# A change to a kernel

A Trainium2 kernel in raw Bass. Each change is traced through the code before it is run; then its result is given, and at the end why.

## The inputs

From the reference program:

~~~python
D_MODEL = 1024
BATCH = 1
SEQ = 256
DEPTH = 1
GRID_W = 64
CTX_LEN = 256
MIX_W = D_MODEL
F_GROUPS = 4
F_DIM = D_MODEL // 8
FOURIER_W = F_GROUPS * F_DIM
GDN_HEADS = 4
GDN_DK = D_MODEL // 8
GDN_DV = D_MODEL // 8
QK_W = GDN_HEADS * GDN_DK
V_W = GDN_HEADS * GDN_DV
IN_W = FOURIER_W + 2 * QK_W + 2 * V_W + 4 * GDN_HEADS
SHORT_CONV = 3
CHUNK = 64
D_FF = ((8 * D_MODEL // 3 + 127) // 128) * 128
EPS = 1e-6
DEPTH_2 = 2
N_MIXERS = 2
N_LAYERS_A = (DEPTH_2 + 1) // 2
N_LAYERS_B = DEPTH_2 // 2
PLE_DIM = 256
CONV_A_WIDTH = 3
D_RNN = D_MODEL
LRU_BLOCK = 256
N_LRU_BLOCKS = D_RNN // LRU_BLOCK
CONV_B_WIDTH = 4
RG_C = 8.0
N_GROUPS = 4
EXPERTS_PER_GROUP = 8
N_EXPERTS = N_GROUPS * EXPERTS_PER_GROUP
TOP_K = 2
D_EXPERT = 512
ROUTE_BLOCK = 128
_drawn_inputs = setup_inputs
def setup_inputs(seed=0):
    out = dict(first_inputs(seed))
    for name, value in second_inputs(seed + 1).items():
        if name != "x":
            out[name + "_2"] = value
    return out
def setup_inputs(seed=0):
    import zlib
    import numpy as np
    out = dict(_drawn_inputs(seed))
    spreads = {}
    factors = {'b_rgate_b_2': 59.177,
     'b_igate_b_2': 31.412,
     'b_router_group_2': 5.198,
     'b_router_expert_2': 4.119,
     'norm_ple_2': 3.757,
     'b_ple_gate_2': 31.043}
    for name, (base, spread) in spreads.items():
        noise = np.random.default_rng([zlib.crc32(name.encode()), seed]).standard_normal(out[name].shape)
        drawn = base * np.exp(spread * noise) if base else spread * noise
        out[name] = __import__('jax').numpy.asarray(drawn.astype(out[name].dtype))
    for name, factor in factors.items():
        out[name] = (out[name] * factor).astype(out[name].dtype)
    return out
~~~

## The kernel

This version passes the check below. Parts that the changes do not touch are left out, as marked.

~~~python
import math
import numpy as np
import concourse.bass as bass
from concourse import mybir
F32 = mybir.dt.float32
F32R = mybir.dt.float32r
I32 = mybir.dt.int32
U32 = mybir.dt.uint32
ALU = mybir.AluOpType
ACT = mybir.ActivationFunctionType
AX = mybir.AxisListType.X
P = 128
D = 1024
KT = D // P
SEQ = 256
NH = SEQ // P
# ... lines 17 to 21 left out
EPS = 1e-6
RG_C = 8.0
# ... lines 24 to 38 stand in the diff
    f"{n}_and_others" for n in ("natural_log_exp", "silu", "sigmoid", "gelu_apprx_tanh", "exp", "sqrt"))
BANKS = 4
LOG1P = [1.0 / (2 * i + 1) for i in range(8)]
def layout(items):
    at, out = 0, {}
# ... lines 44 to 47 left out
PARAMS, PARAMS_N = layout([
    ("c", 16), ("b_ada", 48), ("g_pre_mix", 8), ("g_post_mix", 8), ("g_pre_ffn", 8), ("g_post_ffn", 8),
# ... lines 50 to 56 stand in the diff
])
MASKS, MASKS_N = layout([("neg", 2 * P)])
# ... lines 59 to 72 left out
def expert_loads(place):
    return len(range(place, EXPERT_CHUNKS, EXPERT_SLOTS))
# ... lines 75 to 80 stand in the diff
    quad, kind, y = place_of(q)
    n = layer * QUADS + quad + 1
    if kind == 2:
        return "down_mm", 2 * n
    if in_parts(quad, kind) and y < TOGETHER - 1:
        return "part_mm", (2 * layer + kind) * (TOGETHER - 1) + y + 1
    return ("gate_mm", "up_mm")[kind], n
def plan():
    first, n, use, at = {}, 0, {}, 0
# ... lines 90 to 99 left out
    for c, last in enumerate((4, 8, 10, 12, 14)):
# ... lines 101 to 112 left out
    for layer in range(2):
# ... lines 114 to 121 left out
    loads, until, turn = [0] * RING, {}, 0
# ... lines 123 to 125 left out
    for name, count, _ in DENSE:
        moe = name.startswith("moe")
        for c in range(RING if moe else count):
# ... lines 129 to 138 left out
                r, turn = (LOAD_SLOTS - 1, 0)[c], 1
            else:
# ... lines 141 to 147 stand in the diff
                high_slot[n], high_after[n] = r, held_until.get((n, r), until.get(r))
                until[r] = free[n]
# ... lines 150 to 171 left out
SEMAPHORES = [
# ... lines 173 to 177 left out
    "gate_cols", "gc_exp", "kk_mm", "g_rows", "b_rows", "g_diff", "g_masked", "decay", "qd_exp", "att_exp",
    "at_ready", "qk_mm", "att_ready", "solved", "tt_zero", "diag_act", "diag_pool", "scaled_v", "qd_ready",
# ... lines 180 to 186 stand in the diff
    "part_mm", "down_half", "w_high", "w_low", "w_low_dve", "x_high", "prod_ready", "y_ready", "cat_gated", "lru_mul",
] + [f"slot_full{r}" for r in range(RING)] + ["odd_full0", "odd_full1", "spare_full", "halves_full"] + [f"dense_free{b}" for b in range(BANKS)] \
  + [f"ov_{what}{layer}" for layer in range(2) for what in ("full", "gu", "sg", "hh", "t", "ht", "down", "add")]
def build(nc, t):
    S = {name: nc.alloc_semaphore(name) for name in SEMAPHORES}
# ... lines 192 to 194 left out
        at = nc.sbuf_base - 4 * int(np.prod(shape[1:]))
        rounded[tensor.name] = nc.alloc_sbuf_tensor_at(f"{name}_rounded", shape, F32R, offset=at)
        return tensor
    def rv(ap):
        return bass.AP(rounded[ap.tensor.name], ap.offset, ap.ap)
    ring = [both_ways(f"ring{r}", [P, CHUNK]) for r in range(RING)]
    bank = [nc.alloc_psum_tensor(f"bank{b}", [P, 512], F32) for b in range(8)]
    hT = nc.alloc_sbuf_tensor("hT", [P, KT, SEQ], F32)
    xn = both_ways("xn", [P, KT, 2, SEQ])
    params = both_ways("params", [P, PARAMS_N])
# ... lines 205 to 208 left out
    spare = both_ways("spare", [P, CHUNK])
    flag = nc.alloc_sbuf_tensor("flag", [P, 1], I32)
    def par(name, a=0, size=None):
        at, n = PARAMS[name]
        return params[:, at + a:at + (n if size is None else a + size)]
    def con(name):
        at, n = CONSTS[name]
        return consts[:, at:at + n]
    def wk(name, size=None, off=0):
        at, n = WORK[name]
        return work[:, at + off:at + off + (size or n)]
    def flat(at, n):
        assert at + n <= WORK_N
        return work[:, at:at + n]
    ident, ones, strict = con("ident"), con("ones"), con("strict")
# ... lines 224 to 288 left out
    y_low = [sq1[:, 2 * x:2 * x + 2] for x in range(2)]
    weighed, slot_w = flat(5632, 256), flat(7600, 1)
# ... lines 291 to 298 stand in the diff
    rstd_tok = flat(7340, 2)
    rstd_sb = flat(19552, SEQ)
    def rt(at, n):
        return flat(6728 + at, NH * n).rearrange("p (u c) -> p u c", u=NH)
# ... lines 303 to 306 left out
    def ple_y(layer, b):
        if b == 0:
            return flat(6400, 2 * 1208).rearrange("p (k t) -> p k t", k=2)[:, :, 0:SEQ]
        return pT[:, layer] if b == 1 else sq1[:, 2 * b:2 * b + 2]
# ... lines 311 to 315 left out
    th, gi = ([flat(8192 + 1024 * (2 * i + d), 6144).rearrange("p (f k t) -> p f k t", f=6, k=4)[:, 0:5:4] for d in range(2)]
# ... lines 317 to 325 left out
    yh = flat(4096, 2048).rearrange("p (k t) -> p k t", k=KT)
    xh = sq1
# ... lines 328 to 337 stand in the diff
        if r is None:
            before = layer * sum(transfers(x) for x in range(place, EXPERT_CHUNKS, EXPERT_SLOTS))
        else:
            before = ARRIVAL[FIRST[f"moe{layer}"] + r] // 16 - 1
        eng.wait_ge(S[expert_slots[place][1]], 16 * (before + sum(transfers(x) for x in range(place, q + 1, EXPERT_SLOTS))))
    def expert_columns(q, at, n):
        parts = expert_slots[q % EXPERT_SLOTS][0]
        size = CHUNK // len(parts)
        return parts[at // size][:, at % size:at % size + n]
    def arrived(eng, n, half=1):
        if n in HALVED and half == 0:
            eng.wait_ge(S["half_full"], 16 * (HALVED.index(n) + 1))
# ... lines 350 to 360 left out
    def _(sp):
        def load(n, src, size):
            if LOAD_AFTER[n]:
                sem, value = LOAD_AFTER[n]
                sp.wait_ge(S[sem], value)
            sp.dma_start(ring[SLOT[n]][:, 0:size], src).then_inc(S[f"slot_full{SLOT[n]}"], 16)
        sp.dma_start(ctxT, t["ctx"]).then_inc(S["token_load"], 16)
        sp.dma_start(hT[:], t["x"]).then_inc(S["token_load"], 16)
        seen = 0
        for name, count, size in DENSE:
            base = FIRST[name]
            if not name.startswith("moe"):
                if name == "w_out_b":
                    up = t["w_up"][1].rearrange("e (p j) f -> e p (j f)", j=KT)
                    sp.wait_ge(S["dense_full"], USE["in_b"] + 2)
                    sp.dma_start(spare[:].rearrange("p (e c) -> p e c", e=TOGETHER),
                                 up[0:TOGETHER][:, :, 0:CHUNK // 4].rearrange("e p c -> p e c")).then_inc(S["spare_full"], 16)
# ... lines 378 to 385 left out
            def expert(q, only=None):
                quad, kind, y = place_of(q)
                parts, full = expert_slots[q % EXPERT_SLOTS]
                first, size = quad * TOGETHER, CHUNK // len(parts)
                if (quad, kind) == (QUADS - 1, 2) and y > 1:
                    columns = weights[kind][first:first + TOGETHER].rearrange("e p (j n) -> e p j n", j=4)[:, :, 2:4, 512 * (y - 2):512 * (y - 1)]
                    for e in range(TOGETHER):
                        sp.dma_start(expert_columns(q, CHUNK // 4 * e, CHUNK // 4).rearrange("p (j n) -> p j n", j=2), columns[e])\
                            .then_inc(S[full], 16)
                    return
                for x, out in enumerate(parts):
                    if only not in (None, x):
                        continue
                    if in_parts(quad, kind):
                        n = TOGETHER // len(parts)
                        columns = slice(CHUNK // 4 * y, CHUNK // 4 * y + CHUNK // 4)
                        sp.dma_start(out.rearrange("p (e c) -> p e c", e=n),
                                     weights[kind][first + n * x:first + n * x + n][:, :, columns].rearrange("e p c -> p e c")).then_inc(S[full], 16)
                    else:
                        sp.dma_start(out, weights[kind][first + y][:, size * x:size * x + size]).then_inc(S[full], 16)
            def load_embedding():
                sp.wait_ge(*((S["h_ready"], KT), (S["dense_full"], USE["out_b"]))[layer])
                sp.dma_start(ple_w, t["dense"][N_DENSE + layer][:, 0:2 * D]).then_inc(S["ple_w_load"], 16)
            def released_slots(places):
                for p in places:
                    name, value = LOAD_AFTER[base + EXPERT_RINGS[p]]
                    sp.wait_ge(S[name], value)
                    expert(p)
            if layer == 0:
                load_embedding()
# ... lines 416 to 435 stand in the diff
                    sp.wait_ge(S["route_ready"], layer + 1)
                    over = sp.value_load(flag[0:1, 0:1], min_val=0, max_val=1)
                    with sp.If(over > 0):
                        with sp.Fori(0, E) as e:
                            sp.wait_ge(S[f"ov_down{layer}"], e * 4 + 1)
                            for r, w in ((1, gate), (3, up)):
                                sp.dma_start(ring[r][:], w[e]).then_inc(S[f"ov_full{layer}"], 16)
# ... lines 443 to 448 stand in the diff
            n = FIRST[f"ple{layer}"]
            sp.wait_ge(S[LOAD_AFTER[n][0]], LOAD_AFTER[n][1])
            for (a, b), full in zip(parts_of(n), ("half_full", f"slot_full{SLOT[n]}")):
                sp.dma_start(ring[SLOT[n]][:, a:b], t["dense"][seen][:, a:b]).then_inc(S[full], 16)
        for half in range(2):
            part = slice(4 * half, 4 * half + 4)
            sp.wait_ge(S["fin_ready"], half + 1)
            sp.dma_start(t["out"][:, part], yT[:, part]).then_inc(S["out_store"], 16)
        sp.wait_ge(S["out_store"], 32)
    @block.tensor
    def _(pe):
        mm = nc.tensor.matmul
        count = {}
        def signal(ins, name):
            ins.then_inc(S[name], 1)
            count[name] = count.get(name, 0) + 1
            return count[name]
# ... lines 466 to 482 left out
        def dense_split(use, tiles, x, ready=None, n_k=KT, width=512):
# ... lines 484 to 521 left out
        def projection(stage, chunk, uses, x, ready, ahead=None, between=None, step=None, together=0):
            def tiles(b):
                return USE[stage] + b, [(FIRST[chunk] + b // 2, (2 * b + i) % 4) for i in range(2)]
# ... lines 525 to 529 left out
        def sum_squares(tiles=range(KT), squared=sq1):
# ... lines 531 to 698 left out
        for s in range(2):
            for pair in range(2):
                pe.wait_ge(S[("p5_act", "p5_dve")[pair]], s + 1)
# ... lines 702 to 731 left out
        def key_weights(n):
            for d in range(2):
                e, u = 2 * n + d, token_of(n, d)
                pe.wait_ge(S["egk_ready"], EGK_ORDER.index(e) + 1)
# ... lines 736 to 789 left out
        xs = [xnT[:, k] for k in range(KT)]
# ... lines 791 to 794 left out
        def norm_input(tiles=range(KT), squared=sq1):
# ... lines 796 to 809 left out
        w_r = par("w_router").rearrange("p (l k c) -> p l k c", l=2, k=KT)
        def token_sums(tiles):
            for k in tiles:
                if k % 2 == 0:
                    pe.wait_ge(S["sq_ready"], 4 * (count["norms"] + 1) + k // 2 + 1)
                for u in range(NH):
                    last = mm(bank[5][:, u:u + 1], sq1[:, k, P * u:P * u + P], ones[:, 0:1], start=k == u == 0,
                              stop=k == KT - 1 and u == 1)
            if tiles[-1] == KT - 1:
                signal(last, "ss_ready")
                count["norms"] += 1
# ... lines 821 to 827 stand in the diff
        def routing_ahead(layer):
            token_sums(early)
            router(layer, early)
# ... lines 831 to 840 stand in the diff
                released(pe, moe.last_use[layer] - 3 + m)
                for i in range(4):
                    last = nc.tensor.transpose(bank[m][:, P * i:P * i + P],
# ... lines 844 to 872 stand in the diff
                    out = bank[2 + k // 4][:, P * (k % 4):P * (k % 4) + P]
                    for u in range(NH):
                        last = mm(out, xtok[:, u, k], rv(oneh[:, u].rearrange("p x s -> p (x s)")).bitcast(F32),
                                  start=u == 0, stop=u == NH - 1)
                return last
            def gather(i):
                pe.wait_ge(S["onehot"], done + i + 1)
                gathered().then_inc(S["gather_mm"], 1)
            def overflow(over):
                with pe.If(over > 0):
# ... lines 883 to 906 left out
                    pe.wait_ge(S[f"ov_add{layer}"], 6 * E + 1)
                    gathered().then_inc(S[f"ov_gu{layer}"], 1)
                    pe.wait_ge(S[f"ov_add{layer}"], 6 * E + 2)
                    nc.tensor.nop()
            def scatter(i, parts=range(4)):
                pe.wait_ge(S["y_low"], done + layer + i + 1)
                pe.wait_ge(S["chosen"], done + i + 1)
                for q in parts:
# ... lines 915 to 922 left out
                    for x in range(2):
                        at = P * (2 * q + x) % 512
                        rest = y_low[q // 2][:, at // SEQ, at % SEQ:at % SEQ + P]
                        mm(b[:, SEQ * x:SEQ * x + SEQ], rv(y_high[q // 2][:, at:at + P]), rv(chosen), start=True, stop=False)
                        last = mm(b[:, SEQ * x:SEQ * x + SEQ], rv(rest), rv(chosen), start=False, stop=True)
# ... lines 928 to 935 stand in the diff
                return slice(SLOTS * y, SLOTS * y + SLOTS)
            def up_or_gate(i, kind, out, sem):
                first, parts = (3 * i + kind) * TOGETHER, in_parts(i, kind)
                for k in range(KT):
                    if parts and k % 2 == 0:
# ... lines 941 to 950 left out
            def down(i, half, j):
                first, parts = (3 * i + 2) * TOGETHER, in_parts(i, 2)
# ... lines 953 to 967 left out
            for i in range(QUADS):
                pe.wait_ge(S["xg_act"], done + i + 1)
                pe.wait_ge(S["xg_dve"], done + i + 1)
                if i == QUADS - 1:
# ... lines 972 to 977 stand in the diff
                    gather(i + 1)
                if i:
# ... lines 980 to 986 stand in the diff
                if i:
# ... lines 988 to 990 left out
                for u in range(NH):
# ... lines 992 to 1039 left out
        moe.last_use = [USE["out_a"] + 3, USE["out_b"] + 3]
# ... lines 1041 to 1090 left out
    def bc(ap, shape):
        for _ in range(len(shape) - len(ap.shape)):
            ap = ap.unsqueeze(len(ap.shape))
        return ap.to_broadcast(shape)
    @block.scalar
    def _(act):
        count = {}
        def signal(ins, name):
            ins.then_inc(S[name], 1)
            count[name] = count.get(name, 0) + 1
            return count[name]
        def after(ins):
            act.wait_ge(S["act_step"], signal(ins, "act_step"))
        def free(ins, use):
            ins.then_inc(S[f"dense_free{use % BANKS}"], 1)
        def full(use):
            act.wait_ge(S["dense_full"], use + 1)
# ... lines 1108 to 1112 left out
        def squares(src, waits, out=sq1, sums=bank[4][:, 0:SEQ], rstd=bank[5][:, 0:SEQ]):
            functions(LN_EXP)
            for i, (sem, value) in enumerate(waits):
# ... lines 1116 to 1135 left out
        def scaled_input(at=None, out=xh):
# ... lines 1137 to 1155 left out
        act.dma_start(params[:], t["params"]).then_inc(S["param_load"], 16)
# ... lines 1157 to 1165 left out
        for i in range(4):
            pair = slice(2 * i, 2 * i + 2)
# ... lines 1168 to 1201 left out
        signal(act.activation(gtmp[1], gtmp[1], ACT.Exp, scale=-1.0), "ab_act")
# ... lines 1203 to 1334 left out
        for i in range(4):
# ... lines 1336 to 1338 left out
            pair = slice(2 * i, 2 * i + 2)
# ... lines 1340 to 1344 left out
        act.activation(rstd_sq, rstd_sb, ACT.Exp, scale=-1.0)
        signal(act.activation(rstd_sb, rstd_sb, ACT.Exp, scale=-0.5), "rstd_ready")
# ... lines 1347 to 1358 left out
        released(act, USE["in_a"] + 11)
        high(yh[:, 6:8], yT[:, 6:8])
# ... lines 1361 to 1395 stand in the diff
                if i == QUADS - 1:
                    with act.If(over > 0):
                        with act.Fori(0, E) as e:
                            for u in range(NH):
                                act.wait_ge(S[f"ov_gu{layer}"], e * 4 + (u * 2 + 2))
                                act.activation(sg, bank[0][:], ACT.Silu).then_inc(S[f"ov_sg{layer}"], 1)
                                act.wait_ge(S[f"ov_t{layer}"], e * 2 + u + 1)
                                act.activation(hidT, bank[4][:], ACT.Copy).then_inc(S[f"ov_ht{layer}"], 1)
# ... lines 1404 to 1409 stand in the diff
                    act.wait_ge(S["gather_mm"], done + i + 2)
                    act.activation(xg[:, 0:4], bank[2][:], ACT.Copy).then_inc(S["xg_act"], 1)
                act.wait_ge(S["t_mm"], done + i + 1)
                act.activation(hidT, bank[4][:], ACT.Copy).then_inc(S["ht_sb"], 1)
                act.wait_ge(S["pwt_mm"], done + i + 1)
                act.activation(weighed, bank[4][:, 0:SEQ], ACT.Identity, accum_out=slot_w).then_inc(S["slot_w"], 1)
                act.wait_ge(S["slot_w"], done + i + 1)
                for half in range(2):
                    act.wait_ge(S["down_mm"], 2 * (done + i) + half + 1)
                    act.activation(rv(y_high[half]), bank[6 + half][:], ACT.Identity, scale=slot_w).then_inc(S["y_high"], 1)
# ... lines 1420 to 1425 left out
        def ple(layer):
# ... lines 1427 to 1432 left out
            for b in range(4):
# ... lines 1434 to 1438 left out
                pair = slice(2 * b, 2 * b + 2)
# ... lines 1440 to 1456 left out
        signal(act.activation(nlt[1], nlt[1], ACT.Exp, scale=-1.0), "lru_exp")
# ... lines 1458 to 1469 left out
        for half in range(2):
# ... lines 1471 to 1491 left out
            for b in range(2):
                pair = slice(4 * half + 2 * b, 4 * half + 2 * b + 2)
# ... lines 1494 to 1502 left out
    def _(pool):
        pool.memset(wk("S", KT * 32), 0.0).then_inc(S["zeroed"], 1)
        n_split = [0]
        def split_low(chunks):
            for _ in range(chunks):
                n = SPLITS[n_split[0]]
                for i, (a, b) in enumerate(parts_of(n)):
# ... lines 1510 to 1513 left out
                    pool.tensor_tensor(rv(w), w, rv(high_store[HIGH_SLOT[n]][:, a:b]), ALU.subtract).then_inc(S["w_low"], 1)
# ... lines 1515 to 1523 left out
        for e in range(8):
# ... lines 1525 to 1529 left out
            pool.tensor_tensor(x, x, heads(neg[:, 0]), (ALU.add, ALU.subtract)[d]).then_inc(S["g_masked"], 1)
# ... lines 1531 to 1559 left out
        for e in range(6):
            d, u = e % 2, token_of(e // 2, e % 2)
            pool.tensor_tensor(kd[:, e], ktok[:, u], bc(kdc[:, d, u], shape), ALU.mult).then_inc(S["kd_ready"], 1)
        for e in EGK_ORDER:
            d, u = e % 2, token_of(e // 2, e % 2)
            pool.tensor_tensor(egk[d][:, u], ktok[:, u], bc(begc[:, d, u], shape), ALU.mult).then_inc(S["egk_ready"], 1)
# ... lines 1566 to 1571 stand in the diff
                    pool.wait_ge(S["pwt_mm"], done + i)
                for u in range(NH):
                    last = pool.tensor_tensor(onehw[:, u], rv(oneh[:, u]),
                                              bc(wgt[:, u, TOGETHER * i:TOGETHER * i + TOGETHER], [P, TOGETHER, SLOTS]), ALU.mult)
# ... lines 1576 to 1578 left out
    def _(dve):
        v = nc.vector
        count = {}
        def signal(ins, name):
            ins.then_inc(S[name], 1)
            count[name] = count.get(name, 0) + 1
            return count[name]
        def after(ins):
            dve.wait_ge(S["dve_step"], signal(ins, "dve_step"))
        def free(ins, use):
            ins.then_inc(S[f"dense_free{use % BANKS}"], 1)
        def full(use):
            dve.wait_ge(S["dense_full"], use + 1)
            return bank[use % BANKS]
# ... lines 1593 to 1601 left out
        def weights_low(n, halves=(0, 1)):
            for half in halves:
# ... lines 1604 to 1608 left out
                v.tensor_tensor(rv(w), w, rv(high_store[HIGH_SLOT[n]][:, a:b]), ALU.subtract).then_inc(S["w_low_dve"], 1)
# ... lines 1610 to 1898 left out
        for j in range(KT):
# ... lines 1900 to 1906 left out
            if j % 2:
                n = USE["in_a"] + 3 * (j // 2) + 2
                x = full(n)
                pair = slice((j - 1) % 4, (j - 1) % 4 + 2)
# ... lines 1911 to 1920 left out
        def add_output(stage, layer):
            for b in range(4):
                n = USE[stage] + b
                x = full(n)
                pair = slice(2 * b, 2 * b + 2)
                free(v.tensor_tensor(hT[:, pair], hT[:, pair], x[:].rearrange("p (k t) -> p k t", k=2), ALU.add), n)
                released(dve, n)
                for k in (2 * b, 2 * b + 1):
                    signal(v.tensor_scalar(xnT[:, k], hT[:, k], par("norm_ffn", 8 * layer + k, 1), None, ALU.mult), "xn_ready")
# ... lines 1930 to 1982 stand in the diff
            after(v.tensor_tensor(rt(196, 1), rt(194, 1), rt(62, 1), ALU.mult))
            after(v.tensor_tensor(rt(198, 1), rt(196, 1), rt(190, 1), ALU.mult))
# ... lines 1985 to 2001 stand in the diff
            def take():
                gathered(4).then_inc(S["xg_dve"], 1)
            def overflow(over):
                with dve.If(over > 0):
                    dve.wait_ge(S["onehot_w"], done + QUADS)
                    dve.wait_ge(S["xg_act"], done + QUADS)
                    v.memset(rt(604, 1), 0.0).then_inc(S[f"ov_down{layer}"], 1)
                    with dve.Fori(0, E) as e:
                        dve.wait_ge(S[f"ov_full{layer}"], e * 48 + 48)
                        for u in range(NH):
                            v.memset(rv(oneh[:, 1 - u]).bitcast(F32), 0.0)
                            v.tensor_copy(rv(oneh[:, u]), ident.rearrange("p (x s) -> p x s", x=TOGETHER)).then_inc(S[f"ov_add{layer}"], 1)
# ... lines 2014 to 2028 left out
                    dve.wait_ge(S[f"ov_add{layer}"], 6 * E)
                    select(QUADS - 1, f"ov_add{layer}")
                    dve.wait_ge(S[f"ov_gu{layer}"], 4 * E + 1)
# ... lines 2032 to 2034 left out
            def add(i, parts=range(4)):
                if done + i:
                    dve.wait_ge(S["scat_add"], 4 * (done + i))
                for q in parts:
                    dve.wait_ge(S["scat_mm"], 4 * (done + i) + q + 1)
                    pair = slice(2 * q, 2 * q + 2)
# ... lines 2041 to 2044 left out
            dve.wait_ge(S["route_ready"], layer + 1)
            over = dve.value_load(flag[0:1, 0:1], min_val=0, max_val=1)
            for i in range(QUADS):
# ... lines 2048 to 2063 left out
                v.tensor_scalar(rv(chosen), weighed, 0.0, None, ALU.is_gt).then_inc(S["chosen"], 1)
# ... lines 2065 to 2073 left out
        def ple(layer):
# ... lines 2075 to 2085 left out
            for b in range(4):
                n = USE[f"ple{layer}"] + b
                x = full(n)
                pair = slice(2 * b, 2 * b + 2)
                g = gsb[:, pair]
                free(v.tensor_tensor(g, x[:].rearrange("p (k t) -> p k t", k=2), rstd_sb.unsqueeze(1).to_broadcast([P, 2, SEQ]), ALU.mult), n)
                dve.wait_ge(S["gate_ready"], 8 * layer + b + 1)
# ... lines 2093 to 2145 left out
        def scans(j):
# ... lines 2147 to 2151 left out
            dve.wait_ge(S["gate_ready"], 4 + j // 2 + 1)
# ... lines 2153 to 2184 left out
def tiles(w):
    k, n = w.shape
    return np.ascontiguousarray(w.reshape(k // P, P, n).transpose(1, 0, 2))
def columns(v):
    v = v.reshape(-1, P)
    return np.ascontiguousarray(v.T)
def constants():
# ... lines 2192 to 2195 left out
    parts = {
# ... lines 2197 to 2210 left out
def kernel(**inputs):
# ... lines 2212 to 2215 left out
    each = lambda v: np.broadcast_to(v.reshape(1, -1), (P, v.size))
    w_in, conv = a["w_in"][0], a["w_qkv_conv"][0]
    both = np.stack([a["c"][0], a["c_ctx"]], 1)
    parts = {
        "c": tiles(both), "b_ada": columns(a["b_ada"]), "g_pre_mix": columns(a["g_pre_mix"]),
        "g_post_mix": columns(a["g_post_mix"]), "g_pre_ffn": columns(a["g_pre_ffn"]),
        "g_post_ffn": columns(a["g_post_ffn"]), "w_ab": tiles(w_in[:, 2560:]),
        "conv": conv.reshape(3, 12, P).transpose(2, 1, 0), "a_log": each(a["a_log"]), "dt_bias": each(a["dt_bias"]),
        "g_gdn": columns(a["g_gdn"]), "w_dwc": a["w_dwc"].reshape(9, FT, P).transpose(2, 1, 0),
        "norm_mix": columns(a["norm_mix_2"]), "conv_a": a["conv_a_2"].reshape(3, KT, P).transpose(2, 1, 0),
        "conv_b": a["conv_b_2"].reshape(4, KT, P).transpose(2, 1, 0), "conv_bias": columns(a["conv_bias_b_2"]),
# ... lines 2227 to 2237 stand in the diff
        return [tiles(w[:, n:n + width]).reshape(P, -1) for n in range(0, w.shape[1], width)]
    def tile_order(w, order):
        return np.concatenate([w[:, P * i:P * i + P] for i in order], 1)
# ... lines 2241 to 2269 left out
~~~

## The check

Each version is built for the chip and then run in the instruction-level simulator with its race detector on. The run must end, and the outputs must be finite and agree with the reference within bounds. A version can fail by a data race, a semaphore race, a deadlock, NaN or inf, wrong values, a read of memory that it has not written, or a refusal by the build. The simulator fills memory that was never written with NaN and refuses most reads of bytes that still belong to an earlier tile.

## Change 1, to the kernel above

~~~diff
--- before.py
+++ after.py
@@ -24,15 +24,17 @@
 N_GROUPS = 4
 PER_GROUP = 8
 E = N_GROUPS * PER_GROUP
+LOGITS = 8 + E
 DE = 512
 SLOTS = 32
 TOGETHER = P // SLOTS
 QUADS = E // TOGETHER
 EXPERT_CHUNKS = 3 * E
+EMBEDS = 5
 RING = 6
 LOAD_SLOTS = 4
 EXPERT_SLOTS = 10
-EXPERT_RINGS = (0, 1, None, None, None, None, 2, 4, 3, 5)
+EXPERT_RINGS = (0, 1, None, None, None, 5, 2, 4, 3, None)
 CHUNK = 4096
 NEG = -1e30
 LN_EXP, SILU, SIGMOID, GELU, EXP, SQRT = (
@@ -50,7 +52,7 @@
     ("w_ab", KT * 16), ("conv", 12 * 3), ("a_log", 8), ("dt_bias", 8), ("g_gdn", 1), ("w_dwc", FT * 9),
     ("norm_mix", 16), ("conv_a", 8 * 3), ("conv_b", 8 * 4), ("conv_bias", 8), ("b_rg", 16), ("b_ig", 16),
     ("lam", 16), ("norm_ffn", 16), ("norm_ple", 16), ("b_ple", 16), ("norm_final", 8),
-    ("w_router", 2 * KT * 36), ("b_router", 2 * 36),
+    ("w_router", 2 * KT * LOGITS), ("b_router", 2 * LOGITS),
 ])
 CONSTS, CONSTS_N = layout([
     ("ident", P), ("upper", P), ("lower", P), ("strict", P), ("ones", P), ("sel", P), ("iota", SLOTS), ("iota1", SLOTS), ("eps", 1),
@@ -75,6 +77,8 @@
 def place_of(q):
     quad, at = divmod(q, 3 * TOGETHER)
     return quad, *divmod(at, TOGETHER)
+def transfers_of(q, parts=1):
+    return TOGETHER if q >= EXPERT_CHUNKS - 2 else parts
 def in_parts(quad, kind):
     return quad == QUADS - 1 if kind == 2 else quad == 0
 def consumed_by(layer, q):
@@ -141,7 +145,7 @@
                 r, turn = turn % LOAD_SLOTS, turn + 1
             until[r] = held_until.get((n, r), until.get(r))
             slot[n], arrival[n], load_after[n] = r, 16 * (loads[r] + 1), until.get(r)
-            loads[r] += expert_loads(EXPERT_RINGS.index(r)) if moe else 1
+            loads[r] += sum(transfers_of(q) for q in range(EXPERT_RINGS.index(r), EXPERT_CHUNKS, EXPERT_SLOTS)) if moe else 1
             until[r] = free[n]
             if name in SPLIT and n not in whole:
                 r = LOAD_SLOTS + len(splits) % 2
@@ -180,7 +184,7 @@
     "kd_ready", "egk_ready", "p5_mm", "p5_act", "p5_dve", "p5x_mm", "p5x_act", "p5x_dve", "p6_mm", "p6_act", "p6_dve",
     "p6x_mm", "tt_act", "tt_dve", "w_mm", "w_sb", "vn_mm", "vn_sb", "o_mm", "ds_mm", "s_ready",
     "o_sq", "o_ss", "o_rstd", "cat_ready", "conv_ready", "ffn_silu", "c_sb",
-    "tok_mm", "tok_sb", "gate_ready", "mask_ready", "lg_mm", "lg_sb", "lg_cols", "route_dve", "route_act", "rank_mm", "route_ready",
+    "tok_mm", "tok_sb", "gate_ready", "mask_ready", "lg_mm", "route_dve", "route_act", "rank_mm", "route_ready",
     "onehot", "onehot_w", "gather_mm", "xg_act", "xg_dve", "gate_mm", "up_mm", "sg_sb", "hh_sb", "t_mm", "ht_sb",
     "down_mm", "y_high", "y_low", "pwt_mm", "chosen", "slot_w", "scat_mm", "scat_add",
     "ple_w_load", "half_full", "ple_mm", "ple_sb", "emb_ready", "lru_log", "lru_r", "lru_exp", "lru_var", "lru_sqrt", "fin_ready",
@@ -291,8 +295,7 @@
     chosen = flat(7344, 256)
     oneh = flat(5888, 256).rearrange("p (u x s) -> p u x s", u=NH, x=TOGETHER)
     onehw = flat(6144, 256).rearrange("p (u x s) -> p u x s", u=NH, x=TOGETHER)
-    lgT = flat(6400, 256)
-    lg = flat(6656, 72).rearrange("p (u c) -> p u c", u=NH)
+    lg = flat(6656, NH * LOGITS).rearrange("p (u c) -> p u c", u=NH)
     rankm = flat(7928, NH * E).rearrange("p (u e) -> p u e", u=NH)
     wgt = flat(7996, NH * E).rearrange("p (u e) -> p u e", u=NH)
     wov = flat(8064, NH * E).rearrange("p (u e) -> p u e", u=NH)
@@ -328,10 +331,10 @@
     ov_y = [flat(8192 + 512 * x, 512) for x in range(2)]
     odd = [flat(8192 + CHUNK * x, CHUNK) for x in range(2)]
     halves = [xnT.rearrange("p k t -> p (k t)"), ple_w]
-    others = {2: ([odd[0]], "odd_full0"), 3: ([odd[1]], "odd_full1"), 4: ([spare[:]], "spare_full"), 5: (halves, "halves_full")}
+    others = {2: ([odd[0]], "odd_full0"), 3: ([odd[1]], "odd_full1"), 4: ([spare[:]], "spare_full"), 9: (halves, "halves_full")}
     expert_slots = [([ring[r][:]], f"slot_full{r}") if r is not None else others[p] for p, r in enumerate(EXPERT_RINGS)]
     def transfers(q):
-        return TOGETHER if q >= EXPERT_CHUNKS - 2 else len(expert_slots[q % EXPERT_SLOTS][0])
+        return transfers_of(q, len(expert_slots[q % EXPERT_SLOTS][0]))
     def expert_arrived(eng, layer, q):
         place = q % EXPERT_SLOTS
         r = EXPERT_RINGS[place]
@@ -416,20 +419,18 @@
                 sp.wait_ge(S["h_ready"], 2 * KT)
                 for q in (2, 3, 4):
                     expert(q)
-                released_slots((0, 1, 6, 7, 8, 9))
+                released_slots((0, 1, 6, 7, 8, 5))
             else:
                 released_slots((0, 1))
                 load_embedding()
-                released_slots((8, 9))
+                released_slots((8, 5))
                 sp.wait_ge(S["lru_mul"], 4)
                 expert(2)
                 sp.wait_ge(S["lru_mul"], KT)
                 expert(3)
                 released_slots((6, 7))
             sp.wait_ge(S["tok_mm"], 4 * (layer + 1))
-            expert(5, 0)
-            sp.wait_ge(S["ple_mm"], 4 * (layer + 1))
-            expert(5, 1)
+            expert(9, 0)
             by_tile = t["w_down"][layer].rearrange("e (j p) f -> e p j f", p=P)
             for q in range(EXPERT_SLOTS, EXPERT_CHUNKS):
                 if place_of(q) == (QUADS - 1, 0, 0):
@@ -443,6 +444,9 @@
                             sp.dma_start(ring[5][:].rearrange("p (j f) -> p j f", j=4), by_tile[e]).then_inc(S[f"ov_full{layer}"], 16)
                         sp.wait_ge(S[f"ov_down{layer}"], 4 * E + 1)
                         sp.nop()
+                if q == EXPERT_SLOTS + TOGETHER:
+                    sp.wait_ge(S["ple_mm"], EMBEDS * (layer + 1))
+                    expert(9, 1)
                 name, value = consumed_by(layer, q - EXPERT_SLOTS)
                 sp.wait_ge(S[name], value)
                 expert(q)
@@ -821,7 +825,9 @@
         def router(layer, tiles):
             for k in tiles:
                 pe.wait_ge(S["xn_ready"], KT * n_normed[0] + k + 1)
-                last = mm(bank[7][0:36, 0:SEQ], w_r[:, layer, k], xs[k], start=k == 0, stop=k == KT - 1)
+                for u in range(NH):
+                    last = mm(bank[6][:, LOGITS * u:LOGITS * u + LOGITS], xs[k][:, P * u:P * u + P], w_r[:, layer, k],
+                              start=k == u == 0, stop=k == KT - 1 and u == 1)
             if tiles[-1] == KT - 1:
                 signal(last, "lg_mm")
                 n_normed[0] += 1
@@ -831,10 +837,10 @@
         projection("out_a", "w_out_a", 4, [[x[:, k] for k in range(KT)] for x in (yh, yT)], ("y_ready", 1),
                    lambda: routing_ahead(0))
         def moe(layer):
-            def embedded(b, n):
-                for i in range(2):
+            def embedded(n, *columns):
+                for i, j in enumerate(columns):
                     for k in range(2):
-                        at = D * k + P * (2 * b + i)
+                        at = D * k + P * j
                         last = mm(bank[n][:, SEQ * i:SEQ * i + SEQ], ple_w[:, at:at + P], pT[:, layer, k], start=k == 0, stop=k == 1)
                 signal(last, "ple_mm")
             def tokens(m):
@@ -844,29 +850,20 @@
                                                xnT[:, 4 * (m % 2) + i, P * (m // 2):P * (m // 2) + P], ident)
                 signal(last, "tok_mm")
             router(layer, (4, 5))
-            tokens(0)
             token_sums(late)
             router(layer, (6, 7))
-            tokens(1)
-            pe.wait_ge(S["lg_sb"], layer + 1)
-            for u in range(NH):
-                last = nc.tensor.transpose(bank[6][:, 36 * u:36 * u + 36], lgT[0:36, P * u:P * u + P], ident[0:36, 0:36])
-            signal(last, "lg_cols")
-            tokens(2)
-            tokens(3)
+            for m in range(4):
+                tokens(m)
             pe.wait_ge(S["mask_load"], 32)
             pe.wait_ge(S["ple_w_load"], 16 * (layer + 1))
-            embedded(2, 4)
-            embedded(0, 7)
+            embedded(4, 4)
             pe.wait_ge(S["mask_ready"], layer + 1)
             m0, m1 = rt(240, E)[:, 0], rt(240, E)[:, 1]
             mm(bank[5][:, 0:E], strict, m0, start=True, stop=True)
             mm(bank[5][:, E:2 * E], ones, m0, start=True, stop=False)
-            mm(bank[5][:, E:2 * E], strict, m1, start=False, stop=True)
-            mm(bank[5][:, 2 * E:3 * E], ones, m0, start=True, stop=False)
-            signal(mm(bank[5][:, 2 * E:3 * E], ones, m1, start=False, stop=True), "rank_mm")
-            pe.wait_ge(S["tok_sb"], 4 * layer + 1)
-            embedded(3, 0)
+            signal(mm(bank[5][:, E:2 * E], strict, m1, start=False, stop=True), "rank_mm")
+            mm(bank[7][:, 0:E], ones, m0, start=True, stop=False)
+            signal(mm(bank[7][:, 0:E], ones, m1, start=False, stop=True), "rank_mm")
             done = layer * QUADS
             def gathered():
                 for k in range(KT):
@@ -928,8 +925,7 @@
                     last.then_inc(S["scat_mm"], 1)
             pe.wait_ge(S["tok_sb"], 4 * (layer + 1))
             gather(0)
-            embedded(1, 6)
-            pe.wait_ge(S["ple_sb"], 4 * layer + 3)
+            embedded(6, 5)
             pe.wait_ge(S["route_ready"], layer + 1)
             over = pe.value_load(flag[0:1, 0:1], min_val=0, max_val=1)
             def slots(y):
@@ -972,6 +968,11 @@
                     overflow(over)
                 up_or_gate(i, 0, bank[0], "gate_mm")
                 up_or_gate(i, 1, bank[1], "up_mm")
+                if i == 0:
+                    pe.wait_ge(S["ple_sb"], EMBEDS * layer + 2)
+                    embedded(7, 0, 1)
+                    embedded(4, 6, 7)
+                    embedded(6, 2, 3)
                 if i < QUADS - 1:
                     if i > 1:
                         pe.wait_ge(S["scat_add"], 4 * (done + i - 1))
@@ -980,7 +981,7 @@
                     pe.wait_ge(S["chosen"], done + i)
                 pe.wait_ge(S["hh_sb"], done + i + 1)
                 if i == 0:
-                    pe.wait_ge(S["ple_sb"], 4 * layer + 4)
+                    pe.wait_ge(S["ple_sb"], EMBEDS * (layer + 1))
                 for j in range(4):
                     ins = nc.tensor.transpose(bank[4][:, P * j:P * j + P], hh[:, j:DE:4], ident)
                 ins.then_inc(S["t_mm"], 1)
@@ -1361,35 +1362,29 @@
         split_next()
         def moe(layer):
             squares(hT, uses_free(USE[("out_a", "out_b")[layer]]), sums=bank[5][:, 0:NH], rstd=rstd_tok)
-            def embedded(b, n):
-                act.wait_ge(S["ple_mm"], 4 * layer + (2, 0, 3, 1).index(b) + 1)
-                signal(act.activation(ple_y(layer, b), bank[n][:].rearrange("p (k t) -> p k t", k=2), ACT.Copy), "ple_sb")
-            act.wait_ge(S["lg_mm"], layer + 1)
-            signal(act.activation(lgT[0:36, :], bank[7][0:36, 0:SEQ], ACT.Copy), "lg_sb")
+            def embedded(nth, n, *columns):
+                act.wait_ge(S["ple_mm"], EMBEDS * layer + nth)
+                a, e = columns[0], columns[-1] + 1
+                signal(act.activation(ple_y(layer, a // 2)[:, a % 2:a % 2 + e - a],
+                                      bank[n][:, 0:SEQ * (e - a)].rearrange("p (k t) -> p k t", k=e - a), ACT.Copy), "ple_sb")
             act.wait_ge(S["rstd_ready"], count["rstd_ready"])
             def tokens(m):
                 act.wait_ge(S["tok_mm"], 4 * layer + m + 1)
                 x = bank[m][:].rearrange("p (f k) -> p k f", k=KT)
                 part = (slice(None), m // 2, slice(None), slice(64 * (m % 2), 64 * (m % 2) + 64))
                 signal(act.activation(xtok[part], x, ACT.Identity, scale=rstd_tok[:, m // 2:m // 2 + 1]), "tok_sb")
-            tokens(0)
-            act.wait_ge(S["route_dve"], 2 * layer + 1)
+            for m in range(4):
+                tokens(m)
+            act.wait_ge(S["route_dve"], layer + 1)
             for u in range(NH):
-                last = act.activation(rt(52, 4)[:, u], lg[:, u, 0:4], ACT.Exp, bias=rt(50, 1)[:, u], accum_out=rt(60, 1)[:, u])
-            signal(last, "route_act")
-            tokens(1)
-            tokens(2)
-            act.wait_ge(S["route_dve"], 2 * layer + 2)
+                act.activation(rt(52, 4)[:, u], lg[:, u, 0:4], ACT.Exp, bias=rt(50, 1)[:, u], accum_out=rt(60, 1)[:, u])
             signal(act.activation(rt(190, 1), rt(188, 1), ACT.Exp), "route_act")
-            tokens(3)
-            embedded(2, 4)
-            embedded(0, 7)
-            embedded(3, 0)
+            embedded(1, 4, 4)
             done = layer * QUADS
             functions(SILU)
             act.wait_ge(S["gather_mm"], done + 1)
             act.activation(xg[:, 0:4], bank[2][:], ACT.Copy).then_inc(S["xg_act"], 1)
-            embedded(1, 6)
+            embedded(2, 6, 5)
             act.wait_ge(S["route_ready"], layer + 1)
             over = act.value_load(flag[0:1, 0:1], min_val=0, max_val=1)
             for i in range(QUADS):
@@ -1404,6 +1399,10 @@
                         act.nop()
                 act.wait_ge(S["gate_mm"], done + i + 1)
                 act.activation(sg, bank[0][:], ACT.Silu).then_inc(S["sg_sb"], 1)
+                if i == 0:
+                    embedded(3, 7, 0, 1)
+                    embedded(4, 4, 6, 7)
+                    embedded(5, 6, 2, 3)
                 if i == QUADS - 1:
                     functions(LN_EXP)
                 if i < QUADS - 1:
@@ -1566,6 +1565,7 @@
         split_low(2 + 11 + 8 + 6 + 2)
         for layer in range(2):
             done = layer * QUADS
+            pool.wait_ge(S["route_ready"], layer + 1)
             for i in range(QUADS):
                 pool.wait_ge(S["onehot"], done + i + 1)
                 if done + i:
@@ -1930,53 +1930,53 @@
         add_output("out_a", 0)
         def moe(layer):
             done = layer * QUADS
-            after(v.memset(rt(0, 8), -3e38))
             iota, iota1 = con("iota"), con("iota1")
             roots()
-            dve.wait_ge(S["lg_cols"], layer + 1)
-            g8, gm, gi, oneg, let, les, em, ei = (rt(a, n) for a, n in (
-                (0, 8), (16, 8), (32, 8), (64, 4), (72, 32), (136, 8), (152, 8), (168, 8)))
-            bias = par("b_router", 36 * layer, 36)
+            dve.wait_ge(S["lg_mm"], layer + 1)
+            gm, gi, other, les, em, ei = (rt(a, n) for a, n in ((16, 8), (32, 8), (72, E), (432, E), (152, 8), (168, 8)))
+            bias = par("b_router", LOGITS * layer, LOGITS)
             for u in range(NH):
-                v.scalar_tensor_tensor(g8[:, u, 0:N_GROUPS], bank[6][:, 36 * u:36 * u + N_GROUPS], rstd_tok[:, u:u + 1],
-                                       bias[:, 0:N_GROUPS], ALU.mult, ALU.add)
-            for u in range(NH):
-                last = v.scalar_tensor_tensor(lg[:, u], bank[6][:, 36 * u:36 * u + 36], rstd_tok[:, u:u + 1], bias,
+                last = v.scalar_tensor_tensor(lg[:, u], bank[6][:, LOGITS * u:LOGITS * u + LOGITS], rstd_tok[:, u:u + 1], bias,
                                               ALU.mult, ALU.add)
             after(last)
             for u in range(NH):
-                last = v.max(gm[:, u], g8[:, u])
+                last = v.max(gm[:, u], lg[:, u, 0:8])
             after(last)
-            signal(v.tensor_scalar(rt(50, 1), gm[:, :, 0:1], -1.0, None, ALU.mult), "route_dve")
             for u in range(NH):
-                last = v.max_index(gi[:, u].bitcast(U32), gm[:, u], g8[:, u])
+                last = v.max_index(gi[:, u].bitcast(U32), gm[:, u], lg[:, u, 0:8])
             after(last)
-            first_group = gi.bitcast(U32)[:, :, 0:1]
-            after(v.tensor_tensor(oneg, iota[:, 0:N_GROUPS].unsqueeze(1).to_broadcast([P, NH, N_GROUPS]),
-                                  first_group.to_broadcast([P, NH, N_GROUPS]), ALU.is_equal))
-            for u in range(NH):
-                last = v.tensor_tensor(let[:, u].rearrange("p (e g) -> p e g", g=N_GROUPS),
-                                       lg[:, u, N_GROUPS:].rearrange("p (g e) -> p e g", g=N_GROUPS),
-                                       oneg[:, u].unsqueeze(1).to_broadcast([P, PER_GROUP, N_GROUPS]), ALU.mult)
-            after(last)
-            after(v.reduce_sum(les, let.rearrange("p u (e g) -> p u e g", g=N_GROUPS), axis=AX))
+            by_group = [P, NH, N_GROUPS, PER_GROUP]
+            after(v.tensor_tensor(other.rearrange("p u (g e) -> p u g e", g=N_GROUPS),
+                                  iota[:, 0:N_GROUPS].unsqueeze(1).unsqueeze(3).to_broadcast(by_group),
+                                  gi.bitcast(U32)[:, :, 0:1].unsqueeze(3).to_broadcast(by_group), ALU.not_equal))
+            after(v.scalar_tensor_tensor(les, other, NEG, lg[:, :, 8:], ALU.mult, ALU.add))
             for u in range(NH):
                 last = v.max(em[:, u], les[:, u])
             after(last)
-            signal(v.tensor_tensor(rt(188, 1), em[:, :, 1:2], em[:, :, 0:1], ALU.subtract), "route_dve")
             for u in range(NH):
                 last = v.max_index(ei[:, u].bitcast(U32), em[:, u], les[:, u])
             after(last)
-            picked = rt(200, 2)
-            after(v.scalar_tensor_tensor(picked, first_group.to_broadcast([P, NH, 2]), float(PER_GROUP),
-                                         ei.bitcast(U32)[:, :, 0:2], ALU.mult, ALU.add))
             m1, m2, m12 = rt(304, E), rt(368, E), rt(240, E)
-            for i, m in enumerate((m1, m2)):
-                last = v.tensor_tensor(m, iota[:, 0:E].unsqueeze(1).to_broadcast([P, NH, E]),
-                                       picked[:, :, i:i + 1].to_broadcast([P, NH, E]), ALU.is_equal)
-            after(last)
+            pair = [P, 2, NH, E]
+            after(v.tensor_tensor(flat(6728 + 304, 2 * NH * E).rearrange("p (i u e) -> p i u e", i=2, u=NH),
+                                  iota.unsqueeze(1).unsqueeze(1).to_broadcast(pair),
+                                  ei.bitcast(U32)[:, :, 0:2].rearrange("p u i -> p i u").unsqueeze(3).to_broadcast(pair), ALU.is_equal))
             signal(v.tensor_tensor(m12, m1, m2, ALU.add), "mask_ready")
-            dve.wait_ge(S["route_act"], 2 * layer + 2)
+            v.tensor_scalar(rt(50, 1), gm[:, :, 0:1], -1.0, None, ALU.mult)
+            signal(v.tensor_tensor(rt(188, 1), em[:, :, 1:2], em[:, :, 0:1], ALU.subtract), "route_dve")
+            dve.wait_ge(S["mask_ready"], layer + 1)
+            dve.wait_ge(S["rank_mm"], 2 * layer + 1)
+            ranks = bank[5][:, 0:2 * E].rearrange("p (u e) -> p u e", u=NH)
+            after(v.scalar_tensor_tensor(rankm, ranks, 1.0, m12, ALU.add, ALU.mult))
+            def select(i, name="onehot"):
+                for u in range(NH):
+                    last = v.tensor_tensor(rv(oneh[:, u]), iota1.unsqueeze(1).to_broadcast([P, TOGETHER, SLOTS]),
+                                           bc(rankm[:, u, TOGETHER * i:TOGETHER * i + TOGETHER], [P, TOGETHER, SLOTS]), ALU.is_equal)
+                last.then_inc(S[name], 1)
+            select(0)
+            dve.wait_ge(S["rank_mm"], 2 * layer + 2)
+            after(v.reduce_max(rt(496, 1)[:, 0], bank[7][:, 0:E], axis=AX))
+            dve.wait_ge(S["route_act"], layer + 1)
             v.reciprocal(rt(62, 1), rt(60, 1))
             after(v.tensor_scalar(rt(192, 1), rt(190, 1), 1.0, None, ALU.add))
             after(v.reciprocal(rt(194, 1), rt(192, 1)))
@@ -1985,17 +1985,7 @@
             v.tensor_tensor(m1, m1, rt(196, 1).to_broadcast([P, NH, E]), ALU.mult)
             after(v.tensor_tensor(m2, m2, rt(198, 1).to_broadcast([P, NH, E]), ALU.mult))
             after(v.tensor_tensor(wgt, m1, m2, ALU.add))
-            dve.wait_ge(S["rank_mm"], layer + 1)
-            ranks = bank[5][:, 0:2 * E].rearrange("p (u e) -> p u e", u=NH)
-            after(v.scalar_tensor_tensor(rankm, ranks, 1.0, m12, ALU.add, ALU.mult))
-            def select(i, name="onehot"):
-                for u in range(NH):
-                    last = v.tensor_tensor(rv(oneh[:, u]), iota1.unsqueeze(1).to_broadcast([P, TOGETHER, SLOTS]),
-                                           bc(rankm[:, u, TOGETHER * i:TOGETHER * i + TOGETHER], [P, TOGETHER, SLOTS]), ALU.is_equal)
-                last.then_inc(S[name], 1)
-            select(0)
-            after(v.reduce_max(rt(496, 1)[:, 0], bank[5][:, 2 * E:3 * E], axis=AX))
-            after(v.scalar_tensor_tensor(wov, rankm, float(SLOTS + 1), wgt, ALU.is_ge, ALU.mult))
+            v.scalar_tensor_tensor(wov, rankm, float(SLOTS + 1), wgt, ALU.is_ge, ALU.mult)
             signal(v.tensor_scalar(flag[:], rt(496, 1)[:, 0], float(SLOTS), None, ALU.is_gt), "route_ready")
             def gathered(k):
                 return v.tensor_copy(xg[:, k:k + 4], bank[2 + k // 4][:].rearrange("p (k s) -> p k s", k=4))
@@ -2227,11 +2217,11 @@
         "b_rg": columns(a["b_rgate_b_2"]), "b_ig": columns(a["b_igate_b_2"]), "lam": columns(a["lam_b_2"]),
         "norm_ffn": columns(a["norm_ffn_2"]), "norm_ple": columns(a["norm_ple_2"]), "b_ple": columns(a["b_ple_gate_2"]),
         "norm_final": columns(a["norm_final_2"]),
-        "w_router": np.stack([tiles(np.concatenate([a["w_router_group_2"][l], a["w_router_expert_2"][l]], 1))
+        "w_router": np.stack([tiles(np.concatenate([a["w_router_group_2"][l], np.zeros((D, 8 - N_GROUPS)), a["w_router_expert_2"][l]], 1))
                               for l in range(2)], 1),
-        "b_router": each(np.concatenate([a["b_router_group_2"], a["b_router_expert_2"]], 1)),
+        "b_router": each(np.concatenate([a["b_router_group_2"], np.full((2, 8 - N_GROUPS), NEG), a["b_router_expert_2"]], 1)),
     }
-    params = np.concatenate([parts[n].reshape(P, -1) for n in PARAMS], 1)
+    params = np.concatenate([parts[n].reshape(P, -1) for n in PARAMS], 1).astype(np.float32)
     assert params.shape == (P, PARAMS_N) and consts.shape == (P, CONSTS_N) and masks.shape == (P, MASKS_N)
     dft["w_f"] = a["w_fourier"][0].transpose(1, 0, 2).reshape(P, -1)
     def chunks(w, width=512):
~~~

### Trace

1. Inventory in diff order.
- Constants: `LOGITS`=40, `EMBEDS`=5. Ring 5 moves from place 9 to place 5, and `halves` moves from place 5 to place 9.
- Params: the router fields grow from 576+72 to 640+80 floats.
- `transfers_of` feeds `loads`. `lg_sb` and `lg_cols` go.
- `lgT` goes; `lg` becomes 80 floats at 6656.
- SP: release order changes; `expert(9,0)` follows `tok_mm`, and `expert(9,1)` comes at q=14.
- PE: router into bank 6 as [tokens, 40]; rank sums in banks 5 and 7; five embeds through banks 4, 6, 7, 4, 6.
- ACT: tokens first, one `route_dve` wait, five copies.
- Pool: a wait on `route_ready`.
- DVE: group masking, two rank waits, early `select(0)`.
- Host: padded router weights and bias, float32 cast.

2. SBUF growth is 72 floats, 288 bytes. Named tensors: rings 98304, spare 16384, hT 8192, xn 16384, and work at least 79232 (`flat(19552, SEQ)`). Params with 22 `FT` tiles are 1379 floats, 5516 bytes. Visible constants take 3332. That is about 227.3 kB against 229376 bytes of active partition. WORK_N and lines 205 to 208 are left out, so the sum is a lower bound and the space question stays a residual risk.

3. Does `lg` collide with `rt`? `lg` covers 6656..6736 and `rt` starts at 6728. The old `rt(0, 8)` is gone; the first used field is `rt(16, 8)` at 6744. `other` is 72..136, `em` 152..168, `ei` 168..184, m12 240..304, m1 304..368, m2 368..432, `les` 432..496, and the maximum sits at 496. These are disjoint. `ple_y` 0 holds 6400..6656 and 7608..7864, clear of `lg`, `slot_w` at 7600 and `rankm` at 7928.

4. Router accumulation. `start=k == u == 0` fires once in bank 6. The Trainium skill's PSUM page says that first matmul clears the whole bank's bits, so u=1, k=0 overwrites and later k accumulate. Columns 0:40 and 40:80 are disjoint. The operands are [128 features, 128 tokens] and [128, 40], giving [128, 40], which is legal. Printed PE work between the early and late router calls uses banks 0-3 and 5. Bank 6's last reader before `out_a` is in left-out lines.

5. Is bank 6 reused before DVE reads it? `embedded(6, 5)` follows PE's `mask_ready` wait, and `mask_ready` is raised after the `after(last)` on `lg`. Ordered.

6. Values. Padding logits are 0·rstd + NEG, so the eight-wide `max` never puts them first, and Exp reads only 0:4. `other` is 1 outside the chosen group, so `les` is about -1e30 there and the plain logit inside. Index 8g+e is the global expert, replacing `picked`. For the mask, output order i,u,e has strides 64,32,1 over 7032..7160, exactly m1 then m2. The index operand has strides 1,8,0. Three free dimensions fit the 3-D patterns of a tensor-tensor instruction. Host layout [P,2,8,40] matches the rearrange, and the float64 zeros are cast back.

7. DVE and ACT handshakes. `rt(50)` is written just before the signalled `rt(188)`; the queue is FIFO, so `route_dve` = layer+1 covers both. ACT's two accumulating Exps precede the signalled `rt(190)` on its FIFO. DVE waits `route_act` before reading `rt(60)`. m12 is guarded by DVE's own `mask_ready` wait. `wov` lacks an `after`, but DVE later waits `route_ready`, signalled behind it.

8. Did removing `lg_cols` lose the guard on `rstd_tok`? Formerly it implied ACT had passed its squares. `roots()` still stands in front, and its body is left out. ACT's counterpart waits `rstd_ready`. No printed line shows a failure.

9. Rank counts: two increments per layer, waits 2·layer+1 and +2. The first covers both bank 5 groups, the second bank 7. While DVE reads bank 5, PE writes bank 7: different banks. `embedded(7, 0, 1)` comes after PE's `route_ready` wait, which follows `reduce_max` of bank 7.

10. Does early `select(0)` let Pool read `wgt` too soon? `onehot` now precedes `wgt`. Pool's `pool.wait_ge(S["route_ready"], layer + 1)` is raised after `wgt`, which closes it.

11. Embeds, layer 0. PE raises `ple_mm` 1 (column 4, bank 4) and 2 (column 5, bank 6). ACT copies both into `ple_y` 2 at 0:1 and 1:2, giving `ple_sb`=2. PE waits 2 before reusing banks 4 and 6, so both copies are finished. Columns 2,3 overwrite `pT`, which every embed reads; that copy waits `ple_mm` 5, after the last reader. Transposes into bank 4 wait `ple_sb` 5, also protecting banks 6 and 7 for down. Layer 1 uses 7 and 10 consistently.

12. Can SP deadlock at q=14? It has waited only for chunks 0..3, the gate parts. It then waits `ple_mm` 5, which PE raises after gate and up of quad 0. Those need q=0..7, all loaded beforehand. PE's `ple_sb` 2 needs only gather 0 and ACT copies. Chunk 9 is first needed by down, later. No cycle.

13. Place 9 holds 9,19,...,89: nine chunks of two transfers. It never meets `in_parts`, and 512-column pieces do not cross 2048. Place 5 holds 5..95: nine single transfers plus four for q=95, 13 in all. `transfers_of` gives 13 in `loads`, so layer 1's `before` is right. q=95 writes four 1024-column quarters of ring 5. The `free` entry for ring 5 is in left-out lines; `EXPERT_RINGS.index` style suggests it follows, but that is unconfirmed.

14. Half reloads. `expert(9,0)` overwrites xnT after all `tok_mm`, which PE issues after the router. `expert(9,1)` overwrites `ple_w` after `ple_mm` 5. The wait is for 32, so both DMAs must finish.

15. Weighing: no printed line fails. The riskiest access is Pool's read of `wgt` after the earlier select, closed by its `route_ready` wait. Next is the `pT` overwrite, closed by `ple_mm` 5. Unseen items are SBUF total, bank 6's earlier user, `roots()` and `free`. The forecast is a pass.

Verdict before the run: it passes the check (chance of passing: 80 in 100).

### Result

The version passed the check. It also gave the right result on a Trainium2 chip.

## Why change 1 passed

A near version failed with a data race:

~~~text
RaceCondition: Single-core race (core 0)
READ(ring5) without proper synchronization with prior op WRITE(ring5) that updates slot_full5 to 256, but this READ only waited on slot_full5 >= 240. The prior op is SDMA packets on HWDGE queue of SP (qSPDynamicHW) engines 0,1,2,3,4,5,6,7,8,9,10,11,12,13,14,15 (#189 on engine 0).
Prior Instruction I-453 :  SP DMACopy wait:S[part_mm]>=11 out=[dt.float32@ring5_set:[[4096, 128], [1, 4096]]] in=[dt.float32@in_w_gate_set+20447232:[[4096, 128], [1, 4096]]] queue=qSPDynamicHW mode=Copy oob_is_err=True cce_op=AluOpType.bypass single_packet=False ant_dge_precooked=True  update:S[slot_full5]+=16
[cut]
~~~

From that version to this one:

~~~diff
--- before.py
+++ after.py
@@ -78,4 +78,6 @@
     quad, at = divmod(q, 3 * TOGETHER)
     return quad, *divmod(at, TOGETHER)
+def transfers_of(q, parts=1):
+    return TOGETHER if q >= EXPERT_CHUNKS - 2 else parts
 def in_parts(quad, kind):
     return quad == QUADS - 1 if kind == 2 else quad == 0
@@ -144,5 +146,5 @@
             until[r] = held_until.get((n, r), until.get(r))
             slot[n], arrival[n], load_after[n] = r, 16 * (loads[r] + 1), until.get(r)
-            loads[r] += expert_loads(EXPERT_RINGS.index(r)) if moe else 1
+            loads[r] += sum(transfers_of(q) for q in range(EXPERT_RINGS.index(r), EXPERT_CHUNKS, EXPERT_SLOTS)) if moe else 1
             until[r] = free[n]
             if name in SPLIT and n not in whole:
@@ -333,5 +335,5 @@
     expert_slots = [([ring[r][:]], f"slot_full{r}") if r is not None else others[p] for p, r in enumerate(EXPERT_RINGS)]
     def transfers(q):
-        return TOGETHER if q >= EXPERT_CHUNKS - 2 else len(expert_slots[q % EXPERT_SLOTS][0])
+        return transfers_of(q, len(expert_slots[q % EXPERT_SLOTS][0]))
     def expert_arrived(eng, layer, q):
         place = q % EXPERT_SLOTS
~~~

The easiest place to break was the cumulative count on ring 5. The change moves ring 5 to place 5, whose chunks are q=5,15,...,95. Chunk 95 is loaded by four DMAs (`TOGETHER if q >= EXPERT_CHUNKS - 2`), so layer 0 raises `slot_full5` by 9+4=13 transfers, not ten. The wait in layer 1 takes `before` from `ARRIVAL`, which comes from `loads[r]`. The passing version sums `transfers_of(q)` there and gets 13. `transfers` calls the same function.

The near version added `expert_loads(...)`, which is ten, so every layer 1 wait on ring 5 was 48 too low. I-453 fits: `part_mm` 11 is the release of layer 1 chunk 5, and source offset 20447232 is layer 1's expert 7 of `w_gate`, so it loads q=15. Its update to 256 is transfer 16, which leaves one earlier load: 1+13+2. The short count would make q=15 wait for only 208.

The message does not name the reader, likely PE's read of q=15. Its figure 240 equals the true value after q=5, and also the short wait for q=35; which one is meant is open. The deciding rule comes from the code and the message: a wait must count every earlier increment on that semaphore, up to and including the load it waits for.

The trace in hindsight. The forecast was right. Step 13 decided it: "nine single transfers plus four for q=95, 13 in all" recounts correctly and is what the near version got wrong.



Step 2 rested on a lower bound, step 4 on an unseen earlier user of bank 6, step 8 on the body of `roots()`, and step 13 on the unprinted `free` entry for ring 5. The build settles the space doubt, and the simulator pass with its race detector settles the ordering doubts for the simulated program. The chip run gave the right result.

To carry over. When a ring changes place in a rotation where some chunks take several DMAs, recount the semaphore increments of that place over the whole first layer. Compare that total with the base that the second layer's waits start from.
